# A change to a kernel

A Trainium2 kernel in Tile. Each change is traced through the code before it is run; then its result is given, and at the end why.

## The inputs

From the reference program:

~~~python
D_MODEL = 1024
BATCH = 1
SEQ = 512
DEPTH = 2
GRID_W = 64
CTX_LEN = 256
N_BRANCH = 4
BRANCH_W = D_MODEL // 4
HEAD_DIM = 64
MLA_HEADS = 4
MLA_NOPE = 64
MLA_ROPE = 32
MLA_V = 64
MLA_Q_RANK = 256
MLA_KV_RANK = 128
SWA_Q_HEADS = 4
SWA_KV_HEADS = 2
WINDOW = 128
SWA_BLOCK = 128
AXA_Q_HEADS = 4
AXA_KV_HEADS = 2
LRU_WIDTH = BRANCH_W
LRU_BLOCKS = 4
LRU_BLOCK = LRU_WIDTH // LRU_BLOCKS
LRU_C = 8.0
CONV_W = 4
CONV_LEFT = 2
Q_BLOCK = 128
ROPE_THETA = 10000.0
RMS_EPS = 1e-6
NEG_INF = -1e30
IN_SIZES = (MLA_Q_RANK, MLA_KV_RANK, MLA_ROPE,
            SWA_Q_HEADS * HEAD_DIM, SWA_KV_HEADS * HEAD_DIM, SWA_KV_HEADS * HEAD_DIM,
            AXA_Q_HEADS * HEAD_DIM, AXA_KV_HEADS * HEAD_DIM, AXA_KV_HEADS * HEAD_DIM,
            LRU_WIDTH,
            N_BRANCH * BRANCH_W,
            N_BRANCH * D_MODEL)
IN_COLS = sum(IN_SIZES)
kernel_name = 'hybrid_parallel_mla_swa_axial_rglru_dit'
~~~

The reference program's inputs, by name, type and shape:

~~~text
x: float32 [1, 512, 1024]
c: float32 [1, 1024]
ctx: float32 [1, 256, 1024]
c_ctx: float32 [1024]
w_mod: float32 [2, 1024, 3072]
b_mod: float32 [2, 3072]
norm_w: float32 [2, 1024]
w_in: float32 [2, 1024, 6816]
mla_cq_norm: float32 [2, 256]
mla_ckv_norm: float32 [2, 128]
mla_w_uq: float32 [2, 256, 384]
mla_w_ukv: float32 [2, 128, 512]
mla_q_norm: float32 [2, 96]
mla_k_norm: float32 [2, 96]
swa_q_norm: float32 [2, 64]
swa_k_norm: float32 [2, 64]
swa_sink: float32 [2, 4]
axa_q_norm: float32 [2, 64]
axa_k_norm: float32 [2, 64]
lru_conv_w: float32 [2, 4, 256]
lru_conv_b: float32 [2, 256]
lru_w_r: float32 [2, 2, 4, 64, 64]
lru_b_r: float32 [2, 2, 256]
lru_w_i: float32 [2, 2, 4, 64, 64]
lru_b_i: float32 [2, 2, 256]
lru_lambda: float32 [2, 2, 256]
w_branch: float32 [2, 4, 256, 1024]
w_out: float32 [2, 1024, 1024]
~~~

## The kernel

This version passes the check below. Parts that the changes do not touch are left out, as marked.

~~~python
import numpy as np
import concourse.bass as bass
from concourse import mybir
from concourse.masks import make_identity
F32 = mybir.dt.float32
F32R = mybir.dt.float32r
BF16 = mybir.dt.bfloat16
AF = mybir.ActivationFunctionType
ALU = mybir.AluOpType
AX = mybir.AxisListType
PSUM = bass.MemoryType.PSUM
DRAM = bass.MemoryType.DRAM
DEPTH, D, SEQ, CTX, GRID_W = 2, 1024, 512, 256, 64
TOK = SEQ + CTX
NXT, NT = SEQ // 128, TOK // 128
KT = D // 128
EPS = 1e-6
MLA, SWA, AXA, LRU = 0, 1, 2, 3
# ... lines 19 to 21 left out
RV_MQ, RV_MK, RV_SQ, RV_SK, RV_AQ, RV_AK, RV_SINK, RV_N = 0, 96, 192, 256, 320, 384, 448, 452
TB_CH, TB_SH, TB_CM, TB_SM, TB_N = 0, 256, 512, 640, 768
def slot_names():
    s = []
    for j in range(2):
        s += [('lru', j, h) for h in range(2)]
# ... lines 28 to 34 stand in the diff
        s += [('mrg', f, h) for h in range(2)]
    for b in range(4):
        s += [('br', b, fp) for fp in range(4)]
    for f in range(8):
        s += [('out', f, h) for h in range(2)]
    return {n: i for i, n in enumerate(s)}
SLOT = slot_names()
NS = len(SLOT)
def body(tc, xT, c2, ccol, wmod, wmod0, pvec, rvec, tabs, wall, out):
# ... lines 44 to 47 left out
    with st:
        cst = st.enter_context(tc.tile_pool(name="cst", bufs=1))
        wp = st.enter_context(tc.tile_pool(name="wp", bufs=5))
        sb = st.enter_context(tc.tile_pool(name="sb", bufs=1))
        tp = st.enter_context(tc.tile_pool(name="tp", bufs=2))
        dp = st.enter_context(tc.tile_pool(name="dp", bufs=1, space=DRAM))
        pg = st.enter_context(tc.tile_pool(name="pg", bufs=2, space=PSUM))
        ps = st.enter_context(tc.tile_pool(name="ps", bufs=1, space=PSUM))
# ... lines 56 to 62 stand in the diff
            return sb.tile([128, TOK], F32, name=name, tag="g3", bufs=4)
        def gt3(name):
            return sb.tile([128, TOK], F32, name=name, tag="gt", bufs=3)
        def gps(name):
            return pg.tile([128, 512], F32, name=name, tag="g")
        def tps(name):
            return pt.tile([128, 512], F32, name=name, tag="t")
# ... lines 70 to 96 left out
        with contextlib.nullcontext():
# ... lines 98 to 110 left out
            for n in (15, 13, 11, 9, 7, 5, 3, 1):
                dve.tensor_tensor(out=ab, in0=ab, in1=u, op=ALU.mult)
                dve.tensor_scalar(out=ab, in0=ab, scalar1=1.0 / n, scalar2=None, op0=ALU.add)
            dve.scalar_tensor_tensor(out=ab, in0=ab, scalar=2.0, in1=s, op0=ALU.mult, op1=ALU.mult)
            dve.tensor_tensor(out=ab, in0=ab, in1=r, op=ALU.add)
            dve.tensor_scalar(out=sp2, in0=ab, scalar1=2.0, scalar2=None, op0=ALU.mult)
# ... lines 117 to 134 stand in the diff
            t = cst.tile([128, 16], F32, name="scol")
            th = tp.tile([128, 16], F32, name="scolt", tag="sm5")
            sp.dma_start(out=t, in_=ccol)
            act.activation(out=th, in_=t, func=AF.Tanh, scale=0.5)
            act.activation(out=th, in_=th, func=AF.Identity, scale=0.5, bias=half_b[:, 0:1])
# ... lines 140 to 163 left out
        def scale1(l, f):
            if 8 <= f < 16:
                k = f - 8
                dve.tensor_scalar(out=s1[l][:, k, :], in0=mod[l][:, f, :], scalar1=1.0,
                                  scalar2=pv[:, PV_NORM + 8 * l + k:PV_NORM + 8 * l + k + 1],
                                  op0=ALU.add, op1=ALU.mult)
# ... lines 170 to 176 stand in the diff
                act.activation(out=th, in_=th, func=AF.Identity, scale=0.5, bias=half_b[:, 0:1])
                dve.tensor_tensor(out=t, in0=t, in1=th, op=ALU.mult)
                ts.append(t)
            return ts
        def modvec(l, f, sc, tile_fn, both=True):
            w = tile_fn(f"wm{l}_{f}")
# ... lines 183 to 186 left out
            for i in range(2 if both else 1):
                dst = junk if (both and i == 0) else w
# ... lines 189 to 198 left out
        SEGS = [(0, SEQ), (SEQ, CTX)]
        def sumsq(xk, k, state):
# ... lines 201 to 203 left out
            else:
                sq = p4("sq")
                act.activation(out=sq[:, :TOK], in_=xk, func=AF.Square)
                pool.tensor_tensor(out=state['acc'], in0=state['acc'], in1=sq[:, :TOK], op=ALU.add)
        def rstd_bcast(state):
            acc = state['acc']
# ... lines 210 to 223 left out
            h = sb.tile([128, 2, TOK], F32R, name=f"hx{l}_{k}", tag="hx", bufs=8)
# ... lines 225 to 232 left out
        def fgemm(l, key, hx, segs):
            ws = [wload(l, key + (h,)) for h in range(2)]
            res = []
            for o, n in segs:
                p = gps("fg")
                for k in range(KT):
                    w = ws[k // 4]
                    c = (k % 4) * 128
                    mm3(p[:, :n], (w[0][:, c:c + 128], w[1][:, c:c + 128]),
                        (hx[k][:, 0, o:o + n], hx[k][:, 1, o:o + n]), k == 0, k == KT - 1)
                res.append(p)
            return res
        def tload(l, g, n=256):
            return [wload(l, (g, i), 2 * n) for i in range(4)]
        def tgemm(p, ws, n, hx, t):
# ... lines 248 to 255 stand in the diff
        def head_norm(raw, T, H, Dh, gain, rope):
            G = T * H
            N = G * Dh
            r3 = raw.rearrange("p (g d) -> p g d", g=G)
            sq = tp.tile([128, 512], F32, name="hn_sq", tag="sa", bufs=1)
            act.activation(out=sq[:, :N], in_=raw, func=AF.Square)
            ss = tp.tile([128, 8], F32, name="hn_ss", tag="hss", bufs=3)
# ... lines 263 to 266 left out
            if rope is not None:
# ... lines 268 to 271 left out
                tail = r3[:, :, Dh - R:Dh].rearrange("p (t h) d -> p t h d", t=T)
# ... lines 273 to 275 left out
                sinb = sin.rearrange("p (t d) -> p t d", t=T).unsqueeze(2).to_broadcast([128, T, H, R])
                pool.tensor_tensor(out=v2[:, :, :, :hR], in0=tail[:, :, :, hR:], in1=sinb[:, :, :, :hR], op=ALU.mult)
                pool.tensor_tensor(out=v2[:, :, :, hR:], in0=tail[:, :, :, :hR], in1=sinb[:, :, :, hR:], op=ALU.mult)
                dve.tensor_tensor(out=v1, in0=tail, in1=cosb, op=ALU.mult)
                dve.tensor_tensor(out=tail, in0=v1, in1=v2, op=ALU.add)
        def raw_tile(name):
# ... lines 282 to 300 stand in the diff
            rope = lambda t: (cosh[:, t * 64:t * 64 + 128], sinh[:, t * 64:t * 64 + 128], 64) if t < NXT else None
            def kv_tail(ta, kr):
                tk = slice(ta * 128, ta * 128 + 256)
                kd = tp.tile([128, 512], F32, name="kdup", tag="sb", bufs=1)
                dve.tensor_copy(out=kd.rearrange("p (g e d) -> p g e d", g=4, e=2),
                                in_=kr.rearrange("p (g d) -> p g d", g=4).unsqueeze(2).to_broadcast([128, 4, 2, 64]))
                tr = gps("kt")
                for e in range(2):
                    for j in range(2):
                        c = (2 * j + e) * 128
                        pe.transpose(tr[:, c:c + 128], kd[:, (2 * e + j) * 128:(2 * e + j) * 128 + 128], ident)
                for j in range(2):
                    src = tr[:, j * 256:j * 256 + 256]
                    act.activation(out=kT[j][:, 0, tk], in_=src, func=AF.Copy)
                    dve.tensor_tensor(out=kT[j][:, 1, tk], in0=src, in1=kT[j][:, 0, tk].bitcast(F32), op=ALU.subtract)
            def q_tail(ta, qr):
                tk = slice(ta * 128, ta * 128 + 256)
                tr = gps("qt")
                for e in range(2):
                    for j in range(2):
                        c = (2 * j + e) * 128
                        pe.transpose(tr[:, c:c + 128], qr[:, (2 * e + j) * 128:(2 * e + j) * 128 + 128], ident)
                for j in range(2):
                    src = tr[:, j * 256:j * 256 + 256]
                    act.activation(out=qT[j][0:64, 0, tk], in_=src[0:64], func=AF.Copy)
                    act.activation(out=qT[j][64:128, 1, tk], in_=src[64:128], func=AF.Copy)
                    dve.tensor_tensor(out=qT[j][64:128, 0, tk], in0=src[0:64],
# ... lines 328 to 361 stand in the diff
                pend.pop(0)()
        def attn_pair(smm, t0, nl, scale, negsink, sink, v, vh, done):
            L = (nl + 2) * 128
            c0 = 512 - 128 * nl
# ... lines 366 to 414 left out
        def gqa_attn(j, t, qT, kT, v, y, window, negsink, sink):
            tq = slice(t * 128, t * 128 + 128)
            if t >= NXT:
                t0, nl = 0, 0
            elif window:
                t0 = max(t - 1, 0)
                nl = min(t + 1, NXT - 1) - t0 + 1
            else:
                t0, nl = 0, NXT
            def smm(o, i, k0, n):
                masks = []
                if window and k0 < SEQ:
                    masks = [(a, b) for a, b in ((t - 1, 0), (t + 1, 128)) if t0 <= a < t0 + nl]
                for w in range(2):
                    pe.matmul(out=o, lhsT=qT[j][:, i, tq], rhs=kT[j][:, w, k0:k0 + n], start=(w == 0),
                              stop=(w == 1 and not masks), skip_group_check=True)
                for e, (a, b) in enumerate(masks):
                    pe.matmul(out=o[:, (a - t0) * 128:(a - t0) * 128 + 128], lhsT=identb, rhs=maskb[:, b:b + 128],
                              start=False, stop=(e == len(masks) - 1), skip_group_check=True)
            def done(o):
# ... lines 435 to 457 stand in the diff
            kro = tp.tile([128, NT, 32], F32, name="kro", tag="kro", bufs=1)
            def tail(ta, raw, m, isq):
                tk = slice(ta * 128, ta * 128 + 256)
                tr = gps("ct")
                M = m // 128
                for kk in range(M):
                    for e in range(2):
                        pe.transpose(tr[:, (2 * kk + e) * 128:(2 * kk + e) * 128 + 128],
                                     raw[:, e * m + kk * 128:e * m + kk * 128 + 128], ident)
                for kk in range(M):
                    src = tr[:, kk * 256:kk * 256 + 256]
                    g = pv[:, PV_CQ + 2 * l + kk:PV_CQ + 2 * l + kk + 1] if isq else pv[:, PV_CKV + l:PV_CKV + l + 1]
                    hi, lo = (cqT[0][:, kk, tk], cqT[1][:, kk, tk]) if isq else (ckT[:, 0, tk], ckT[:, 1, tk])
# ... lines 471 to 519 stand in the diff
                    for e in range(2):
                        pe.transpose(tr[0:96, (2 * h + e) * 128:(2 * h + e) * 128 + 128],
                                     raw[:, (2 * e + h) * 96:(2 * e + h) * 96 + 96], ident)
# ... lines 523 to 536 stand in the diff
                for e in range(2):
                    act.activation(out=k4[:, e, :, 0:64], in_=p4d[:, e, 0], func=AF.Copy)
# ... lines 539 to 559 stand in the diff
                c = (k % 4) * 128
                for j in range(2):
                    w = ws[j][k // 4]
                    for (o, n), p in zip(SEGS, zs[j]):
                        mm3(p[:, :n], (w[0][:, c:c + 128], w[1][:, c:c + 128]),
                            (hx[k][:, 0, o:o + n], hx[k][:, 1, o:o + n]), k == 0, k == KT - 1)
            X12 = []
            for j in range(2):
# ... lines 568 to 573 left out
                for (o, n), p in zip(SEGS, z):
                    dve.tensor_scalar(out=u[:, o:o + n], in0=p[:, :n], scalar1=cw(2),
                                      scalar2=pv[:, PV_CB + 2 * l + j:PV_CB + 2 * l + j + 1], op0=ALU.mult, op1=ALU.add)
                    for tap, a, b, c, d in ((0, 2, n, 0, n - 2), (1, 1, n, 0, n - 1), (3, 0, n - 1, 1, n)):
                        dve.scalar_tensor_tensor(out=u[:, o + a:o + b], in0=p[:, c:d], scalar=cw(tap),
# ... lines 579 to 585 stand in the diff
                cs = slice(512 * d, 512 * d + 512)
                raw = g3("lgr")[:, :512]
# ... lines 588 to 599 stand in the diff
                    def gate(g, dst):
                        w = (wh, wl)
                        c = (4 * d + 2 * g + j) * 128
                        for o, n in SEGS:
                            p = tps("lg")
                            mm3(p[:, :n], (w[0][:, c:c + 128], w[1][:, c:c + 128]), (X2[:, 0, o:o + n], X2[:, 1, o:o + n]), True, True)
                            act.activation(out=dst[:, o:o + n], in_=p[:, :n], func=AF.Tanh, scale=0.5,
                                           bias=hb[:, 8 * g + ci:8 * g + ci + 1])
# ... lines 608 to 619 left out
                    if d == 0:
                        dve.tensor_tensor_scan(out=H[:, SEQ:], data0=T3[:, SEQ:], data1=T4[:, SEQ:], initial=0.0,
                                               op0=ALU.mult, op1=ALU.add)
                        dve.tensor_tensor_scan(out=H[:, :SEQ], data0=T3[:, :SEQ], data1=T4[:, :SEQ],
                                               initial=H[:, TOK - 1:TOK], op0=ALU.mult, op1=ALU.add)
                    else:
# ... lines 626 to 641 stand in the diff
            for j in range(2):
# ... lines 643 to 678 stand in the diff
            for o, n in segs:
                p = gps("og")
                for k in range(KT):
                    w = ws[k // 4]
# ... lines 683 to 689 left out
        sc = cond()
# ... lines 691 to 699 left out
        for l in range(DEPTH):
            last = l == DEPTH - 1
            segs = SEGS[:1] if last else SEGS
            qtiles = [0, 1, 2, 3] if last else [4, 5, 0, 1, 2, 3]
            hx = []
            for k in range(KT):
                if l == 0:
                    if k % 4 == 0:
                        modvec_pe(0, 2 + k // 4, scol)
                    modvec(0, k, sc, big)
                hx.append(make_hx(l, k, xt[k // 2][:, k % 2, :], rb))
# ... lines 711 to 743 stand in the diff
                t = big(f"xn{l}{fp}")
                n0 = segs[-1][0] + segs[-1][1]
                for e in range(2):
                    xr = g3("xr")
                    sp.dma_start(out=xr[:, :n0], in_=(xT if l == 0 else xs)[fp][:, e, :n0])
                    f = 2 * fp + e
                    p = outproj(l, f, mix, segs)
# ... lines 751 to 756 stand in the diff
                    sp.dma_start(out=out[fp], in_=t[:, :, :SEQ])
                else:
                    sp.dma_start(out=xs[fp], in_=t)
                nxt.append(t)
# ... lines 761 to 778 left out
    return np.ascontiguousarray(np.concatenate(parts, axis=1))
def _layout(i):
# ... lines 781 to 794 left out
    wall = np.zeros((DEPTH, NS, 128, 512), f)
# ... lines 796 to 811 left out
    wb = i['w_branch'].reshape(DEPTH, 4, 2, 128, 4, 2, 128)
    for b in range(4):
        for fp in range(4):
            wall[:, SLOT[('br', b, fp)]] = wb[:, b, :, :, fp].transpose(0, 2, 3, 1, 4).reshape(DEPTH, 128, 512)
    uq = i['mla_w_uq'].reshape(DEPTH, 2, 128, 2, 192)
# ... lines 817 to 823 stand in the diff
                for e in range(2):
                    c = (2 * g + j) * 128 + e * 64
                    wall[:, SLOT[('lg', d)], e * 64:e * 64 + 64, c:c + 64] = i[name][:, d, 2 * j + e]
    ccol = np.stack([i['c'][0], i['c_ctx']]).reshape(2, KT, 128).transpose(2, 1, 0).reshape(128, 16)
    wmod0 = i['w_mod'][0].reshape(KT, 128, 6, 512).transpose(2, 1, 0, 3).reshape(6, 128, 4096)
    return [xc, c2, ccol, wmod, wmod0, pvec, rvec, _tables(), wall]
def kernel(**inputs):
# ... lines 831 to 836 left out
    for name, a in zip(names, _layout({k: np.asarray(v) for k, v in inputs.items()})):
        a = np.ascontiguousarray(a)
        arrays[f"in_{name}_dram"] = a
        args.append(nc.dram_tensor(f"in_{name}_dram", a.shape, mybir.dt.from_np(a.dtype), kind="ExternalInput").ap())
    args.append(nc.dram_tensor("out_0_dram", (4, 128, 2, SEQ), F32, kind="ExternalOutput").ap())
# ... lines 842 to 846 left out
~~~

## The check

Each version is built for the chip and then run in the instruction-level simulator with its race detector on. The run must end, and the outputs must be finite and agree with the reference within bounds. A version can fail by a data race, a semaphore race, a deadlock, NaN or inf, wrong values, a read of memory that it has not written, or a refusal by the build. The simulator fills memory that was never written with NaN and refuses most reads of bytes that still belong to an earlier tile. Tile gives a tile its slot at its first write; tiles of one tag take their slots in the order in which the code first writes them, while other ready work may be reordered; a deadlock over slots is found when the kernel is built. The race detector takes semaphore waits and drains, with what follows from them, as order. Queue order serves between TensorE's matmuls and transposes, except in the row-tile case below; on another engine it does not order a compute instruction's write after an earlier compute instruction's read, whatever the distance. It also counts as data races, when nothing orders them, two engines on one PSUM bank and 32-partition quadrant, reads included; two matmuls from different row tiles of one tiling mode into one bank and quadrant; and two Pool instructions in which different Q7 cores both read or both write the same 16 partitions, the cores being counted from each operand's start partition. A wait on an engine's compute instruction covers its earlier compute instructions. Most reads of SBUF or PSUM bytes last written under another tensor's name are refused, padding included.

## Change 1, to the kernel above

~~~diff
--- before.py
+++ after.py
@@ -28,7 +28,7 @@
     for g in ('sq', 'skv', 'aq', 'akv', 'cq', 'ckv'):
         s += [(g, i) for i in range(4)]
     s += [('lg', h) for h in range(2)]
-    s += [('uq', hp) for hp in range(2)] + [('ukv',)]
+    s += [('uq', hp) for hp in range(2)] + [('ukv', hp) for hp in range(2)]
     for f in range(8):
         s += [('gate', f, h) for h in range(2)]
     for f in range(32):
@@ -56,7 +56,7 @@
         pt = st.enter_context(tc.tile_pool(name="pt", bufs=2, space=PSUM))
         pv_ = st.enter_context(tc.tile_pool(name="pv", bufs=1, space=PSUM))
         def big(name, dt=F32):
-            return sb.tile([128, 2, TOK], dt, name=name, tag="b6", bufs=11)
+            return sb.tile([128, 2, TOK], dt, name=name, tag="b6", bufs=15)
         def p4(name, dt=F32):
             return sb.tile([128, 1024], dt, name=name, tag="p4", bufs=2)
         def g3(name):
@@ -117,18 +117,17 @@
             dve.tensor_scalar(out=sp4, in0=ab, scalar1=-4.0, scalar2=None, op0=ALU.mult)
             dve.tensor_scalar(out=hb, in0=pv[:, PV_BR:PV_BR + 16], scalar1=0.5, scalar2=None, op0=ALU.mult)
         def wload(l, key, n=512):
-            rw = wp.tile([128, 512], F32, name="wraw", tag="wr", bufs=2)
-            lo = wp.tile([128, 512], F32R, name="wlo", tag="wl", bufs=4)
-            raw = rw[:, :n]
+            raw = wp.tile([128, 512], F32, name="wraw", tag="wr", bufs=2)[:, :n]
             sp.dma_start(out=raw, in_=wall[l, SLOT[key], :, :n])
             hi = wp.tile([128, 512], F32R, name="whi", tag="wh", bufs=4)
+            lo = wp.tile([128, 512], F32R, name="wlo", tag="wl", bufs=4)
             act.activation(out=hi[:, :n], in_=raw, func=AF.Copy)
             pool.tensor_tensor(out=lo[:, :n], in0=raw, in1=hi[:, :n].bitcast(F32), op=ALU.subtract)
             return hi, lo
         def mm3(o, a, b, first, last):
-            pe.matmul(out=o, lhsT=a[0], rhs=b[0], start=first, stop=False)
-            pe.matmul(out=o, lhsT=a[1], rhs=b[0], start=False, stop=False)
-            pe.matmul(out=o, lhsT=a[0], rhs=b[1], start=False, stop=last)
+            pe.matmul(out=o, lhsT=a[0], rhs=b[0], start=first, stop=False, skip_group_check=True)
+            pe.matmul(out=o, lhsT=a[1], rhs=b[0], start=False, stop=False, skip_group_check=True)
+            pe.matmul(out=o, lhsT=a[0], rhs=b[1], start=False, stop=last, skip_group_check=True)
         half_b = cst.tile([128, 1], F32, name="half_b")
         dve.memset(half_b, 0.5)
         def silu_col():
@@ -170,7 +169,7 @@
         def cond():
             ts = []
             for i in range(2):
-                t = sb.tile([128, 1024], F32, name=f"sc{i}", tag="y", bufs=4)
+                t = sb.tile([128, 1024], F32, name=f"sc{i}", tag="b6", bufs=15)
                 sp.dma_start(out=t, in_=c2[:, i])
                 th = p4(f"scth{i}")
                 act.activation(out=th, in_=t, func=AF.Tanh, scale=0.5)
@@ -248,8 +247,10 @@
             for k in range(KT):
                 w = ws[k // 2]
                 c = (k % 2) * n
-                mm3(p, (hx[k][:, 0, t * 128:t * 128 + 128], hx[k][:, 1, t * 128:t * 128 + 128]),
-                    (w[0][:, c:c + n], w[1][:, c:c + n]), k == 0, k == KT - 1)
+                for e in range(2):
+                    tk = slice((t + e) * 128, (t + e) * 128 + 128)
+                    mm3(p[:, e * 256:e * 256 + n], (hx[k][:, 0, tk], hx[k][:, 1, tk]),
+                        (w[0][:, c:c + n], w[1][:, c:c + n]), k == 0 and e == 0, k == KT - 1)
         def rstd(ss, H, n):
             pool.tensor_scalar(out=ss[:, :H], in0=ss[:, :H], scalar1=1.0 / n, scalar2=EPS, op0=ALU.mult, op1=ALU.add)
             pool.tensor_tensor(out=ss[:, :H], in0=ss[:, :H], in1=mhalf.to_broadcast([128, H]), op=ALU.pow)
@@ -282,19 +283,23 @@
             return tp.tile([128, 512], F32, name=name, tag="raw", bufs=3)
         tails = []
         LAG = 2
-        def unit(tail, lag=LAG):
+        def unit(tail=lambda: None, lag=LAG):
             tails.append(tail)
             while len(tails) > lag:
                 tails.pop(0)()
         def flush():
             while tails:
                 tails.pop(0)()
+        def run(*lists):
+            steps = [((i + 0.5) / len(x), j, f) for j, x in enumerate(lists) for i, f in enumerate(x)]
+            for _, _, f in sorted(steps, key=lambda e: e[:2]):
+                f()
         PAIRS = (4, 0, 2)
         def split_v(v, ta, p, T=2):
             for e in range(T):
                 act.activation(out=v[:, ta + e, :, 0:64], in_=p[:, e], func=AF.Copy)
                 dve.tensor_tensor(out=v[:, ta + e, :, 64:128], in0=p[:, e], in1=v[:, ta + e, :, 0:64].bitcast(F32), op=ALU.subtract)
-        def gqa_prep(l, hx, qg, kg, gq, gk, qtiles, then, mid):
+        def gqa_prep(l, hx, qg, kg, gq, gk, qtiles):
             qT = [big(f"qT{l}{qg}{j}", F32R) for j in range(2)]
             kT = [big(f"kT{l}{qg}{j}", F32R) for j in range(2)]
             v = big(f"v{l}{qg}", F32R).rearrange("p a b -> p (a b)").rearrange("p (t h d) -> p t h d", t=NT, h=2)
@@ -328,34 +333,29 @@
                                       in1=qT[j][0:64, 0, tk].bitcast(F32), op=ALU.subtract)
                     dve.tensor_tensor(out=qT[j][0:64, 1, tk], in0=src[64:128],
                                       in1=qT[j][64:128, 1, tk].bitcast(F32), op=ALU.subtract)
-            w = tload(l, kg)
-            for ta in PAIRS:
+            wt = {}
+            def kv(ta):
+                if kg not in wt:
+                    wt[kg] = tload(l, kg)
                 p = gps("tg")
-                for e in range(2):
-                    tgemm(p[:, e * 256:e * 256 + 256], w, 256, hx, ta + e)
+                tgemm(p, wt[kg], 256, hx, ta)
                 kr = raw_tile("kraw")[:, :256]
                 p3 = p.rearrange("p (t n) -> p t n", t=2)
                 act.activation(out=kr.rearrange("p (t n) -> p t n", t=2), in_=p3[:, :, 0:128], func=AF.Copy)
                 split_v(v, ta, p3[:, :, 128:256].rearrange("p t (h d) -> p t h d", h=2))
                 head_norm(kr, 2, 2, 64, gk, rope(ta))
-                unit(lambda ta=ta, kr=kr: kv_tail(ta, kr))
-            if mid is not None:
-                mid()
-            w = tload(l, qg)
-            for ta in PAIRS:
-                if ta not in qtiles:
-                    continue
+                unit(lambda: kv_tail(ta, kr))
+            def q(ta):
+                if qg not in wt:
+                    wt[qg] = tload(l, qg)
                 p = gps("tg")
-                for e in range(2):
-                    tgemm(p[:, e * 256:e * 256 + 256], w, 256, hx, ta + e)
+                tgemm(p, wt[qg], 256, hx, ta)
                 qr = raw_tile("qraw")
                 act.activation(out=qr, in_=p, func=AF.Copy)
                 head_norm(qr, 2, 4, 64, gq, rope(ta))
-                def tail(ta=ta, qr=qr):
-                    q_tail(ta, qr)
-                    if ta == 2:
-                        then(qT, kT, v)
-                unit(tail)
+                unit(lambda: q_tail(ta, qr))
+            steps = [lambda ta=ta: kv(ta) for ta in PAIRS] + [lambda ta=ta: q(ta) for ta in PAIRS if ta in qtiles]
+            return steps, (qT, kT, v)
         pend = []
         def attn_flush():
             while pend:
@@ -435,23 +435,20 @@
                 tm = tp.tile([128, 256], F32, name="pvt", tag="pvt", bufs=1)
                 act.activation(out=tm[0:64, 0:128], in_=o[64:128, 0:128], func=AF.Copy)
                 act.activation(out=tm[64:128, 0:128], in_=o[0:64, 128:256], func=AF.Copy)
-                dve.tensor_tensor(out=y[0:64, j, tq], in0=o[0:64, 0:128], in1=tm[0:64, 0:128], op=ALU.add)
-                dve.tensor_tensor(out=y[64:128, j, tq], in0=o[64:128, 128:256], in1=tm[64:128, 0:128], op=ALU.add)
+                dve.tensor_tensor(out=tm[0:64, 0:128], in0=o[0:64, 0:128], in1=tm[0:64, 0:128], op=ALU.add)
+                dve.tensor_tensor(out=tm[64:128, 0:128], in0=o[64:128, 128:256], in1=tm[64:128, 0:128], op=ALU.add)
+                pool.tensor_tensor(out=y[:, j, tq], in0=y[:, j, tq], in1=tm[:, 0:128], op=ALU.mult)
             attn_pair(smm, t0, nl, 0.125, negsink, sink, v, j, done)
-        def gqa(l, hx, br, gates, qtiles, rv, before=None):
-            qg, kg, gq, gk = gates
-            y = sb.tile([128, 2, TOK], F32, name=f"y{l}{br}", tag="y", bufs=4)
-            def attend(qT, kT, v):
-                for j in range(2):
-                    for t in qtiles:
-                        sk = ns = None
-                        if br == SWA:
-                            sk = rv[:, RV_SINK + 2 * j:RV_SINK + 2 * j + 2]
-                            ns = rv[:, RV_N + 2 * j:RV_N + 2 * j + 2]
-                        gqa_attn(j, t, qT, kT, v, y, br == SWA, ns, sk)
-                attn_flush()
-            gqa_prep(l, hx, qg, kg, gq, gk, qtiles, attend, before)
-            return y
+        def gqa(l, hx, br, names, qtiles, rv, y):
+            qg, kg, gq, gk = names
+            prep, (qT, kT, v) = gqa_prep(l, hx, qg, kg, gq, gk, qtiles)
+            def step(j, t):
+                sk = ns = None
+                if br == SWA:
+                    sk = rv[:, RV_SINK + 2 * j:RV_SINK + 2 * j + 2]
+                    ns = rv[:, RV_N + 2 * j:RV_N + 2 * j + 2]
+                gqa_attn(j, t, qT, kT, v, y, br == SWA, ns, sk)
+            return prep, [lambda j=j, t=t: step(j, t) for j in range(2) for t in qtiles]
         def mla_c(l, hx, qtiles):
             cqT = [big(f"cqT{l}{i}", F32R) for i in range(2)]
             ckT = big(f"ckT{l}", F32R)
@@ -471,49 +468,46 @@
                     act.activation(out=hi, in_=src, func=AF.Copy, scale=g)
                     dve.scalar_tensor_tensor(out=lo, in0=src, scalar=g, in1=hi.bitcast(F32),
                                              op0=ALU.mult, op1=ALU.subtract)
-            for g, n, m in (('ckv', 160, 128), ('cq', 256, 256)):
+            wt = {}
+            def step(g, n, m, ta):
                 isq = g == 'cq'
-                w = tload(l, g, n)
-                for ta in PAIRS:
-                    if isq and ta not in qtiles:
-                        continue
-                    p = gps("tg")
-                    for e in range(2):
-                        tgemm(p[:, e * 256:e * 256 + n], w, n, hx, ta + e)
-                    p3 = p.rearrange("p (t n) -> p t n", t=2)
-                    raw = raw_tile("craw")[:, :2 * m]
-                    r3 = raw.rearrange("p (t n) -> p t n", t=2)
-                    act.activation(out=r3, in_=p3[:, :, :m], func=AF.Copy)
-                    if not isq:
-                        act.activation(out=kro[:, ta:ta + 2, :], in_=p3[:, :, 128:160], func=AF.Copy)
-                    sq = tp.tile([128, 512], F32, name="hn_sq", tag="sa", bufs=1)
-                    ss = tp.tile([128, 8], F32, name="hn_ss", tag="hss", bufs=3)
-                    act.activation(out=sq[:, :2 * m], in_=raw, func=AF.Square)
-                    dve.reduce_sum(out=ss[:, :2], in_=sq[:, :2 * m].rearrange("p (t n) -> p t n", t=2), axis=AX.X)
-                    rstd(ss, 2, m)
-                    dve.tensor_tensor(out=r3, in0=r3, in1=ss[:, :2].unsqueeze(2).to_broadcast([128, 2, m]), op=ALU.mult)
-                    unit(lambda ta=ta, raw=raw, m=m, isq=isq: tail(ta, raw, m, isq))
-            return cqT, ckT, kro
-        def mla_pair(l, hp, cqT, ckT, kro, qtiles, rv, wukv, y):
-            wuq = wload(l, ('uq', hp), 384)
+                if g not in wt:
+                    wt[g] = tload(l, g, n)
+                p = gps("tg")
+                tgemm(p, wt[g], n, hx, ta)
+                p3 = p.rearrange("p (t n) -> p t n", t=2)
+                raw = raw_tile("craw")[:, :2 * m]
+                r3 = raw.rearrange("p (t n) -> p t n", t=2)
+                act.activation(out=r3, in_=p3[:, :, :m], func=AF.Copy)
+                if not isq:
+                    act.activation(out=kro[:, ta:ta + 2, :], in_=p3[:, :, 128:160], func=AF.Copy)
+                sq = tp.tile([128, 512], F32, name="hn_sq", tag="sa", bufs=1)
+                ss = tp.tile([128, 8], F32, name="hn_ss", tag="hss", bufs=3)
+                act.activation(out=sq[:, :2 * m], in_=raw, func=AF.Square)
+                dve.reduce_sum(out=ss[:, :2], in_=sq[:, :2 * m].rearrange("p (t n) -> p t n", t=2), axis=AX.X)
+                rstd(ss, 2, m)
+                dve.tensor_tensor(out=r3, in0=r3, in1=ss[:, :2].unsqueeze(2).to_broadcast([128, 2, m]), op=ALU.mult)
+                unit(lambda: tail(ta, raw, m, isq))
+            return ([lambda ta=ta: step('ckv', 160, 128, ta) for ta in PAIRS],
+                    [lambda ta=ta: step('cq', 256, 256, ta) for ta in PAIRS if ta in qtiles], (cqT, ckT, kro))
+        def mla_pair(l, hp, cqT, ckT, kro, qtiles, rv, y):
+            wt = {}
             qh, ql, kh, kl = [big(f"m{n}{l}{hp}", F32R) for n in ('qh', 'ql', 'kh', 'kl')]
             v = big(f"mv{l}{hp}", F32R).rearrange("p a b -> p (a b)").rearrange("p (t h d) -> p t h d", t=NT, h=2)
             rope = lambda t: (cosm[:, t * 32:t * 32 + 64], sinm[:, t * 32:t * 32 + 64], 32) if t < NXT else None
-            def attend():
-                for a in range(0, len(qtiles), 2):
-                    for h in range(2):
-                        ta = qtiles[a]
-                        def smm(o, i, k0, n, ta=ta, h=h):
-                            tq = slice((ta + i) * 128, (ta + i) * 128 + 128)
-                            mm3(o, (qh[0:96, h, tq], ql[0:96, h, tq]), (kh[0:96, h, k0:k0 + n], kl[0:96, h, k0:k0 + n]), True, True)
-                        def done(o, ta=ta, h=h):
-                            tm = tp.tile([128, 256], F32, name="pvt", tag="pvt", bufs=1)
-                            me, ot = (slice(0, 64), slice(64, 128)) if h == 0 else (slice(64, 128), slice(0, 64))
-                            act.activation(out=tm[me], in_=o[ot], func=AF.Copy)
-                            dve.tensor_tensor(out=y[me, hp, ta * 128:ta * 128 + 256], in0=o[me], in1=tm[me], op=ALU.add)
-                        attn_pair(smm, 0, NXT if ta < NXT else 0, 96.0 ** -0.5, None, None, v, h, done)
-                attn_flush()
-            def tail(ta, raw, hi, lo, last):
+            def attend(ta, h):
+                def smm(o, i, k0, n):
+                    tq = slice((ta + i) * 128, (ta + i) * 128 + 128)
+                    mm3(o, (qh[0:96, h, tq], ql[0:96, h, tq]), (kh[0:96, h, k0:k0 + n], kl[0:96, h, k0:k0 + n]), True, True)
+                def done(o):
+                    tm = tp.tile([128, 256], F32, name="pvt", tag="pvt", bufs=1)
+                    me, ot = (slice(0, 64), slice(64, 128)) if h == 0 else (slice(64, 128), slice(0, 64))
+                    act.activation(out=tm[me], in_=o[ot], func=AF.Copy)
+                    yy = y[me, hp, ta * 128:ta * 128 + 256]
+                    dve.tensor_tensor(out=tm[me], in0=o[me], in1=tm[me], op=ALU.add)
+                    pool.tensor_tensor(out=yy, in0=yy, in1=tm[me], op=ALU.mult)
+                attn_pair(smm, 0, NXT if ta < NXT else 0, 96.0 ** -0.5, None, None, v, h, done)
+            def tail(ta, raw, hi, lo):
                 tk = slice(ta * 128, ta * 128 + 256)
                 tr = gps("mt")
                 for h in range(2):
@@ -523,14 +517,15 @@
                 src = tr[0:96, :].rearrange("p (h n) -> p h n", h=2)
                 act.activation(out=hi[0:96, :, tk], in_=src, func=AF.Copy)
                 dve.tensor_tensor(out=lo[0:96, :, tk], in0=src, in1=hi[0:96, :, tk].bitcast(F32), op=ALU.subtract)
-                if last:
-                    attend()
-            for ta in PAIRS:
+            def kv(ta):
+                if 'k' not in wt:
+                    wt['k'] = wload(l, ('ukv', hp), 256)
+                w = wt['k']
                 p = gps("ukv")
                 for e in range(2):
                     tk = slice((ta + e) * 128, (ta + e) * 128 + 128)
                     mm3(p[:, e * 256:e * 256 + 256], (ckT[:, 0, tk], ckT[:, 1, tk]),
-                        (wukv[0][:, hp * 256:hp * 256 + 256], wukv[1][:, hp * 256:hp * 256 + 256]), True, True)
+                        (w[0][:, :256], w[1][:, :256]), True, True)
                 p4d = p.rearrange("p (t c h d) -> p t c h d", t=2, c=2, h=2)
                 kr = raw_tile("mkraw")[:, :384]
                 k4 = kr.rearrange("p (t h d) -> p t h d", t=2, h=2)
@@ -539,21 +534,28 @@
                     pool.tensor_copy(out=k4[:, e, :, 64:96], in_=kro[:, ta + e:ta + e + 1, :].to_broadcast([128, 2, 32]))
                 split_v(v, ta, p4d[:, :, 1])
                 head_norm(kr, 2, 2, 96, rv[:, RV_MK:RV_MK + 96], rope(ta))
-                unit(lambda ta=ta, kr=kr: tail(ta, kr, kh, kl, False))
-                if ta not in qtiles:
-                    continue
+                unit(lambda: tail(ta, kr, kh, kl))
+            def q(ta):
+                if 'q' not in wt:
+                    wt['q'] = wload(l, ('uq', hp), 384)
+                w = wt['q']
                 p = gps("uq")
                 for e in range(2):
                     tk = slice((ta + e) * 128, (ta + e) * 128 + 128)
                     for kk in range(2):
                         mm3(p[:, e * 192:e * 192 + 192], (cqT[0][:, kk, tk], cqT[1][:, kk, tk]),
-                            (wuq[0][:, kk * 192:kk * 192 + 192], wuq[1][:, kk * 192:kk * 192 + 192]), kk == 0, kk == 1)
+                            (w[0][:, kk * 192:kk * 192 + 192], w[1][:, kk * 192:kk * 192 + 192]), kk == 0, kk == 1)
                 qr = raw_tile("mqraw")[:, :384]
                 act.activation(out=qr, in_=p[:, 0:384], func=AF.Copy)
                 head_norm(qr, 2, 2, 96, rv[:, RV_MQ:RV_MQ + 96], rope(ta))
-                unit(lambda ta=ta, qr=qr: tail(ta, qr, qh, ql, ta == 2))
+                unit(lambda: tail(ta, qr, qh, ql))
+            prep = []
+            for ta in PAIRS:
+                prep.append(lambda ta=ta: kv(ta))
+                if ta in qtiles:
+                    prep.append(lambda ta=ta: q(ta))
+            return prep, [lambda ta=ta, h=h: attend(ta, h) for ta in qtiles[::2] for h in range(2)]
         def lru(l, hx):
-            y = sb.tile([128, 2, TOK], F32, name=f"y{l}{LRU}", tag="y", bufs=4)
             ws = [[wload(l, ('lru', j, h)) for h in range(2)] for j in range(2)]
             zs = [[mk("lz") for _ in SEGS] for mk in (gps, tps)]
             for k in range(KT):
@@ -579,7 +581,7 @@
                                                  in1=u[:, o + a:o + b], op0=ALU.mult, op1=ALU.add)
                 act.activation(out=X2[:, 0, :], in_=u, func=AF.Copy)
                 pool.tensor_tensor(out=X2[:, 1, :], in0=u, in1=X2[:, 0, :].bitcast(F32), op=ALU.subtract)
-            return y, X12
+            return X12
         def lru_scan(l, y, X12):
             wl, wh = p4("lgl", F32R), p4("lgh", F32R)
             for d in range(2):
@@ -588,12 +590,14 @@
                 sp.dma_start(out=raw, in_=wall[l, SLOT[('lg', d)]])
                 act.activation(out=wh[:, cs], in_=raw, func=AF.Copy)
                 pool.tensor_tensor(out=wl[:, cs], in0=raw, in1=wh[:, cs].bitcast(F32), op=ALU.subtract)
-            for j in range(2):
+            X34 = {}
+            def step(j, d):
                 X1, X2 = X12[j]
                 u = X1[:, 0, :]
-                X3 = big(f"lx3_{l}{j}")
-                X4 = big(f"lx4_{l}{j}")
-                for d in range(2):
+                if d == 0:
+                    X34[j] = big(f"lx3_{l}{j}"), big(f"lx4_{l}{j}")
+                X3, X4 = X34[j]
+                if True:
                     T1, T2, T3, T4 = X1[:, 1, :], X3[:, 0, :], X3[:, 1, :], X4[:, 0, :]
                     H = y[:, j, :] if d == 0 else X4[:, 1, :]
                     ci = 4 * l + 2 * d + j
@@ -626,16 +630,13 @@
                         dve.tensor_tensor_scan(out=H[:, ::-1], data0=T3[:, ::-1], data1=T4[:, ::-1], initial=0.0,
                                                op0=ALU.mult, op1=ALU.add)
                         dve.tensor_tensor(out=y[:, j, :], in0=y[:, j, :], in1=H, op=ALU.add)
-        def gate(l, br, hx, y, segs):
-            N = segs[-1][0] + segs[-1][1]
-            for j in range(2):
-                z = fgemm(l, ('gate', 2 * br + j), hx, segs)
-                t = gt3("gt")
-                for (o, n), p in zip(segs, z):
-                    act.activation(out=t[:, o:o + n], in_=p[:, :n], func=AF.Tanh, scale=0.5)
-                    dve.scalar_tensor_tensor(out=t[:, o:o + n], in0=t[:, o:o + n], scalar=1.0, in1=p[:, :n],
-                                             op0=ALU.add, op1=ALU.mult)
-                unit(lambda j=j, t=t: pool.tensor_tensor(out=y[:, j, :N], in0=t[:, :N], in1=y[:, j, :N], op=ALU.mult))
+            return [lambda j=j, d=d: step(j, d) for j in range(2) for d in range(2)]
+        def gate(l, br, j, hx, dst, segs):
+            z = fgemm(l, ('gate', 2 * br + j), hx, segs)
+            for (o, n), p in zip(segs, z):
+                act.activation(out=dst[:, o:o + n], in_=p[:, :n], func=AF.Tanh, scale=0.5)
+                dve.scalar_tensor_tensor(out=dst[:, o:o + n], in0=dst[:, o:o + n], scalar=1.0, in1=p[:, :n],
+                                         op0=ALU.add, op1=ALU.mult)
         def ysplit(l, br, y, segs):
             hi, lo = big(f"yh{l}{br}", F32R), big(f"yl{l}{br}", F32R)
             N = segs[-1][0] + segs[-1][1]
@@ -643,36 +644,41 @@
                 act.activation(out=hi[:, j, :N], in_=y[:, j, :N], func=AF.Copy)
                 dve.tensor_tensor(out=lo[:, j, :N], in0=y[:, j, :N], in1=hi[:, j, :N].bitcast(F32), op=ALU.subtract)
             return hi, lo
-        def merge(l, fp, hx, yb, segs, order, extra):
+        def merge(l, b, first, hx, yb, segs, acc, mix, extra):
             N = segs[-1][0] + segs[-1][1]
-            acc = [g3("acc") for f in range(2)]
-            for bi, b in enumerate(order):
-                w = None
-                for f in range(2):
-                    z = fgemm(l, ('mrg', b * 8 + fp * 2 + f), hx, segs)
-                    if w is None:
-                        w = wload(l, ('br', b, fp))
-                    t = gt3("mt")
-                    for (o, n), p in zip(segs, z):
-                        act.activation(out=t[:, o:o + n], in_=p[:, :n], func=AF.Tanh, scale=0.5)
-                    for o, n in segs:
-                        p = tps("pj")
-                        for kk in range(2):
-                            c = (f * 2 + kk) * 128
-                            mm3(p[:, :n], (w[0][:, c:c + 128], w[1][:, c:c + 128]),
-                                (yb[b][0][:, kk, o:o + n], yb[b][1][:, kk, o:o + n]), kk == 0, kk == 1)
-                        dst = acc[f][:, o:o + n] if bi == 0 else t[:, o:o + n]
-                        dve.scalar_tensor_tensor(out=dst, in0=t[:, o:o + n], scalar=1.0, in1=p[:, :n],
-                                                 op0=ALU.add, op1=ALU.mult)
-                    extra()
-                    if bi:
-                        pool.tensor_tensor(out=acc[f][:, :N], in0=acc[f][:, :N], in1=t[:, :N], op=ALU.add)
-            mk = (lambda n: sb.tile([128, 2, TOK], F32R, name=n, tag="y", bufs=4)) if fp < 2 else (lambda n: big(n, F32R))
-            hi, lo = mk(f"mh{l}{fp}"), mk(f"ml{l}{fp}")
-            for f in range(2):
-                act.activation(out=hi[:, f, :N], in_=acc[f][:, :N], func=AF.Copy)
-                dve.tensor_tensor(out=lo[:, f, :N], in0=acc[f][:, :N], in1=hi[:, f, :N].bitcast(F32), op=ALU.subtract)
-            return hi, lo
+            wb = {}
+            def step(f):
+                fp, e = f // 2, f % 2
+                z = fgemm(l, ('mrg', b * 8 + f), hx, segs)
+                if e == 0:
+                    wb[0] = wload(l, ('br', b, fp))
+                    if first:
+                        acc[fp] = big(f"acc{l}{fp}")
+                w = wb[0]
+                a = acc[fp][:, e, :]
+                t = gt3("mt")
+                for (o, n), p in zip(segs, z):
+                    act.activation(out=t[:, o:o + n], in_=p[:, :n], func=AF.Tanh, scale=0.5)
+                for o, n in segs:
+                    p = tps("pj")
+                    for kk in range(2):
+                        c = (e * 2 + kk) * 128
+                        mm3(p[:, :n], (w[0][:, c:c + 128], w[1][:, c:c + 128]),
+                            (yb[b][0][:, kk, o:o + n], yb[b][1][:, kk, o:o + n]), kk == 0, kk == 1)
+                    dst = a[:, o:o + n] if first else t[:, o:o + n]
+                    dve.scalar_tensor_tensor(out=dst, in0=t[:, o:o + n], scalar=1.0, in1=p[:, :n],
+                                             op0=ALU.add, op1=ALU.mult)
+                extra()
+                if not first:
+                    pool.tensor_tensor(out=a[:, :N], in0=a[:, :N], in1=t[:, :N], op=ALU.add)
+                if mix is not None:
+                    if e == 0:
+                        mix.append((big(f"mh{l}{fp}", F32R), big(f"ml{l}{fp}", F32R)))
+                    hi, lo = mix[fp]
+                    act.activation(out=hi[:, e, :N], in_=a[:, :N], func=AF.Copy)
+                    dve.tensor_tensor(out=lo[:, e, :N], in0=a[:, :N], in1=hi[:, e, :N].bitcast(F32), op=ALU.subtract)
+                unit()
+            return [lambda f=f: step(f) for f in range(8)]
         def outproj(l, f, mix, segs):
             ws = [wload(l, ('out', f, h)) for h in range(2)]
             res = []
@@ -711,33 +717,60 @@
             rv = tp.tile([128, RV_N + 4], F32, name=f"rv{l}", tag="rv", bufs=1)
             sp.dma_start(out=rv[:, :RV_N], in_=rvec[l])
             dve.tensor_scalar(out=rv[:, RV_N:RV_N + 4], in0=rv[:, RV_SINK:RV_SINK + 4], scalar1=-1.0, scalar2=None, op0=ALU.mult)
-            ys, yb = {}, {}
-            ys[LRU], X12 = lru(l, hx)
-            ys[SWA] = gqa(l, hx, SWA, ('sq', 'skv', rv[:, RV_SQ:RV_SQ + 64], rv[:, RV_SK:RV_SK + 64]), qtiles, rv,
-                          lambda: lru_scan(l, ys[LRU], X12))
-            ys[AXA] = gqa(l, hx, AXA, ('aq', 'akv', rv[:, RV_AQ:RV_AQ + 64], rv[:, RV_AK:RV_AK + 64]), qtiles, rv)
-            gate(l, LRU, hx, ys[LRU], segs)
-            gate(l, SWA, hx, ys[SWA], segs)
-            c3 = mla_c(l, hx, qtiles)
-            ys[MLA] = sb.tile([128, 2, TOK], F32, name=f"y{l}{MLA}", tag="y", bufs=4)
-            wukv = wload(l, ('ukv',))
-            mla_pair(l, 0, *c3, qtiles, rv, wukv, ys[MLA])
-            gate(l, AXA, hx, ys[AXA], segs)
-            mla_pair(l, 1, *c3, qtiles, rv, wukv, ys[MLA])
-            gate(l, MLA, hx, ys[MLA], segs)
-            flush()
-            order = (LRU, SWA, AXA, MLA)
-            for b in order:
-                yb[b] = ysplit(l, b, ys[b], segs)
+            N = segs[-1][0] + segs[-1][1]
+            ys = {b: big(f"y{l}{b}") for b in range(4)}
+            yb, acc, mix = {}, {}, []
             todo = []
-            if l == 0:
-                sc = cond()
-                todo = [(0, f) for f in range(16, 24)] + [(1, f) for f in range(24)]
             def extra():
                 if todo:
                     a, f = todo.pop(0)
                     modvec(a, f, sc, p4, both=a == 0 or f < 16)
-            mix = [merge(l, fp, hx, yb, segs, order, extra) for fp in range(4)]
+            def gates(b):
+                def step(j):
+                    gate(l, b, j, hx, ys[b][:, j, :], segs)
+                    unit()
+                return [lambda j=j: step(j) for j in range(2)]
+            def branch(b):
+                yb[b] = ysplit(l, b, ys[b], segs)
+                return merge(l, b, b == SWA, hx, yb, segs, acc, mix if b == LRU else None, extra)
+            sw, sw_at = gqa(l, hx, SWA, ('sq', 'skv', rv[:, RV_SQ:RV_SQ + 64], rv[:, RV_SK:RV_SK + 64]), qtiles, rv, ys[SWA])
+            ax, ax_at = gqa(l, hx, AXA, ('aq', 'akv', rv[:, RV_AQ:RV_AQ + 64], rv[:, RV_AK:RV_AK + 64]), qtiles, rv, ys[AXA])
+            run(sw)
+            run(gates(SWA))
+            run(sw_at, ax + gates(AXA))
+            attn_flush()
+            m1 = branch(SWA)
+            ckv, cq, c3 = mla_c(l, hx, qtiles)
+            run(ckv)
+            run(ax_at, m1[:6] + cq + gates(MLA))
+            attn_flush()
+            m2 = branch(AXA)
+            p0, p0_at = mla_pair(l, 0, *c3, qtiles, rv, ys[MLA])
+            run(p0, m1[6:])
+            flush()
+            run(p0_at, m2[:3])
+            attn_flush()
+            p1, p1_at = mla_pair(l, 1, *c3, qtiles, rv, ys[MLA])
+            run(p1, m2[3:5])
+            flush()
+            run(p1_at, m2[5:])
+            attn_flush()
+            X12 = lru(l, hx)
+            m3 = branch(MLA)
+            scan = lru_scan(l, ys[LRU], X12)
+            run(scan, m3[:5])
+            gl = []
+            for j in range(2):
+                t = gt3("gl")
+                gate(l, LRU, j, hx, t, segs)
+                pool.tensor_tensor(out=ys[LRU][:, j, :N], in0=ys[LRU][:, j, :N], in1=t[:, :N], op=ALU.mult)
+            run(m3[5:])
+            m4 = branch(LRU)
+            if l == 0:
+                sc = cond()
+                todo += [(0, f) for f in range(16, 24)] + [(1, f) for f in range(24)]
+            run(m4)
+            flush()
             nxt = []
             state = {}
             for fp in range(4):
@@ -751,6 +784,8 @@
                     for i, (o, n) in enumerate(segs):
                         dve.scalar_tensor_tensor(out=t[:, e, o:o + n], in0=p[i][:, :n], scalar=mod[l][:, 16 + f, i:i + 1],
                                                  in1=xr[:, o:o + n], op0=ALU.mult, op1=ALU.add)
+                    extra()
+                    extra()
                     if not last:
                         sumsq(t[:, e, :], f, state)
                 if last:
@@ -817,7 +852,9 @@
     for hp in range(2):
         wall[:, SLOT[('uq', hp)], :, :384] = uq[:, :, :, hp].transpose(0, 2, 1, 3).reshape(DEPTH, 128, 384)
     ukv = i['mla_w_ukv'].reshape(DEPTH, 128, 2, 2, 2, 64)
-    wall[:, SLOT[('ukv',)]] = ukv.transpose(0, 1, 2, 4, 3, 5).reshape(DEPTH, 128, 512)
+    ukv = ukv.transpose(0, 1, 2, 4, 3, 5).reshape(DEPTH, 128, 512)
+    for hp in range(2):
+        wall[:, SLOT[('ukv', hp)], :, :256] = ukv[:, :, hp * 256:hp * 256 + 256]
     for d in range(2):
         for g, name in enumerate(('lru_w_r', 'lru_w_i')):
             for j in range(2):
~~~

### Trace

1. Hunks in order.
- Slot names: `('ukv',)` becomes `('ukv', 0)` and `('ukv', 1)`, so NS grows by one.
- Tag `b6` goes from 11 to 15 slots; `cond` moves from tag `y` to `b6`.
- `wload` changes tile order only; `mm3` gains `skip_group_check`.
- `tgemm` does both 128-token halves of one PSUM bank, with one start flag.
- `run` interleaves step lists; `gqa_prep`, `mla_c`, `mla_pair` and `lru_scan` return steps.
- `done` multiplies into a y that already holds the gate; `gate` writes `dst`.
- `merge` goes branch by branch into `acc[fp]` in `b6`; the mix tiles of fp 0 and 1 move to `b6` too.
- The layer body is reordered; `todo` is filled just before `run(m4)`.
- Two `extra()` calls are added per output-projection step; the host layout splits ukv.

2. Space. A `b6` slot is 2·768·4 = 6144 bytes. Before: 11 of `b6` plus 4 of `y` = 92160 bytes per partition. After: 15·6144 = 92160. No printed line keeps tag `y`, so there is no growth.

3. `tgemm`. At k=0, e=0 the start flag is true; at k=0, e=1 it is false. By the Trainium skill's PSUM page, `first_mm` clears the bits of the whole 2 KiB bank on the quadrants written, and a later matmul overwrites where a bit is clear. The e=1 columns 256.. are therefore overwritten first and accumulated from k=1, and no second clear wipes e=0. Correct.

4. ukv. The host writes columns hp·256..+256 of the old matrix to `('ukv', hp)`, columns 0..255. The kernel loads n=256 and reads `w[0][:, :256]`. The same values arrive.

5. Does `done` read y before the gate writes it? SWA: `run(gates(SWA))` precedes `sw_at`. AXA: `gates(AXA)` is in the run before `ax_at`. MLA: `gates(MLA)` is in the `ax_at` run, before `p0_at`. The gate covers 0..N and the q tiles stay inside that range. The Pool operands y and tm are SBUF with equal start partitions; the PSUM read stays on VectorE. LRU's first scan writes `y` before `gl` multiplies it.

6. Slots of `b6`, layer 0. SWA k/v/q 5 + y 1; AXA 5 + y 1: 12. After SWA attention and split: yh/yl 2, AXA 5, y 1, ckT 1 = 9; `m1[:6]` adds acc 3, cq 2, MLA y 1: 15, exact. After AXA attention and its split: 2+1+3+2+1+2 = 11. `p0` with `m1[6:]` adds v, acc3, kh, kl: 15; then qh and ql must wait. Can the release come? The SWA halves are freed by `m1[7]`'s projection matmuls, which come after the q tail in code but do not need qh. The stuck `tr` holds one of two `g` slots, and `fgemm` can pass its two segments through the other. Ready work may be reordered, so those matmuls run and two slots come free. The total then is 2+1+4+2+1+5 = 15. `p1` repeats 15.

7. Later use of `b6`: acc 4, MLA y or its halves, X12 4, X3/X4, LRU y stay at or below 15. In `m4`: mix 8, last acc 1, halves 2, sc 2 = 13. Output projection: mix 8, sc 2, xn 4 = 14.

8. Weight slots, 4 of `wh` and `wl`. `run(p1, m2[3:5])`: keys 0.083, 0.25, ... for `p1` and 0.25, 0.75 for m2, so kv, q, then `m2[3]`. Live there: `wb[0]` from f=2, ukv, uq, plus two `fgemm` loads: five against four. Is that a cycle? The second `fgemm` load waits, but `wb[0]`'s last readers, the f=3 `pj` matmuls, write `tps` tiles in another pool and read only `wb[0]` and `yb`. They do not depend on `fgemm`. Two `t` slots serve the two segments, so `wb[0]` can be released and the load proceeds. `run(p0, m1[6:])` at f=7: ukv's last use, kv(2) at 0.75, sorts before it; live are `wb[0]`, uq and two: four. No cycle shows.

9. The `todo` list. `todo += [(0, f) for f in range(16, 24)] + [(1, f) for f in range(24)]`: 8 + 24 = 32 items. `extra` pops one: `a, f = todo.pop(0)`. Is it called 32 times afterwards? Old code: 4 fp · 4 branches · 2 f = 32 calls, exact. New code: the calls in m1, m2 and m3 of layer 0 run while `todo` is `[]`, because the fill stands after `run(m3[5:])`. `run(m4)` gives 8. The output loop has `extra()` twice per e: 4 · 2 · 2 = 16. Total 24.

10. Which items are popped? m4 trips 1 to 8 take (0,16) to (0,23), in time for layer 0's `mod[l][:, 16 + f, i:i + 1]`. Output trip 1 takes (1,0) and (1,1); trip 8 takes (1,14) and (1,15). Left: (1,16) to (1,23), eight items. The next trip of `for l` executes `todo = []`, and layer 1 never refills since `if l == 0:` guards it. Can other lines supply them? `modvec(0, k, ...)` and `modvec_pe(0, 2 + k // 4, ...)` serve layer 0 only. No printed line drains the list. The lines after `nxt.append(t)` are left out; in the old code the count was exact, so nothing there needed to drain it.

11. The reader. Layer 1, f=0, `p = outproj(l, f, mix, segs)`, then `scalar1`-position operand `mod[l][:, 16 + f, i:i + 1]` with l=1: columns 16..23 of `mod[1]`. The only writer of these is modvec(1, 16..23), which was never issued. The operand is memory that nothing wrote; NaN fill there would go straight into `t` and `out`.

12. Other places. `p4`: `lgl` and `lgh` fill both slots during the scans, and `extra` does nothing then; they are free before `cond`. `sc` is rebound before the first new pop. Closures bind ta through defaults or function arguments.

13. Weighing. The tight slot counts of steps 6 and 8 resolve through reordering, and the build would otherwise object there first. The missing eight modulation columns are certain on every schedule from the printed counts, 24 pops for 32 items; only an unseen drain could undo it. Forecast: the last layer's output projection reads modulation columns that were never written, which would surface as NaN if not caught as such a read.

Verdict before the run: it reads memory that it has not written, or goes out of bounds (chance of passing: 17 in 100).

### Result

The version read memory that it had not written, or went out of bounds.

~~~text
RuntimeError: Attempt to read data for sbuf tensor mod1_103 (id: 16) accessed memory that's uninitialized
~~~

## Trying a fix

Steps 9 to 11 found this fault. The uninitialized `mod1_103` is `mod[1]`: 24 pops leave (1,16) to (1,23) of 32 items unissued. A repair can supply eight more pops within layer 0, clear of the scans that hold both `p4` slots.

~~~diff
--- before.py
+++ after.py
@@ -787,4 +787,5 @@
                     extra()
                     extra()
+                    extra()
                     if not last:
                         sumsq(t[:, e, :], f, state)
~~~

A third `extra()` in each of the eight output-projection trips gives 8 + 8·3 = 32 pops, so (1,23) is issued before layer 1 starts. Layer 1 still finds the list empty. The `b6` total stays at 14 there, since `modvec` takes its tile from `p4`, which serves two such calls per trip already. The risk is a value fault or race in layer 1's output that the missing columns hid. The printed order of gates, merges and tails shows none. Chance of passing: 86 in 100.

The patched version passed the check.

The run confirms that the patched version builds and gives outputs within the bounds; it was not run on a chip. The patch cures the fault: 8 pops in `run(m4)` and 24 in the output loop issue all 32 items, so the gate columns are computed. It takes nothing back from the change, but each output-projection step now carries three `modvec` calls. Which of the change's hunks are needed was not tested.

## Why change 1 failed

The rule comes from the check: most reads of SBUF bytes that nothing wrote are refused. The message names no reader; the likely one is the layer 1 operand `mod[l][:, 16 + f, i:i + 1]` in the output projection. The kernel before the change was protected by filling the list before any merge: 4 · 4 · 2 = 32 calls, all after the fill.

A chip would be harmed (not run): the last layer would scale its projection by whatever those bytes held, since no printed instruction computes the gate.

The trace in hindsight. The forecast was right, and step 9 decided it; steps 10 and 11 followed it to the lost columns and their reader. Recounted, the slot, weight and pop counts hold. Three side remarks are inexact and change nothing. In step 3 the e=1 columns already accumulate within k=0, from the second matmul of `mm3`, not only from k=1. In step 5 ScalarE also reads the PSUM tile `o` in `done`, not VectorE alone. In step 11 the operand is `scalar=` of `scalar_tensor_tensor`, not `scalar1`. Step 10 rested partly on left-out lines after `nxt.append(t)`; the message bears out that nothing there supplied the columns. Steps 6 and 8 leaned on reordering to clear a demand of 17 `b6` slots and five weight tiles. The failing version reached the simulator, and the patched version, which adds only one `extra()` in the output loop, was built with the same tight spots, so no slot deadlock lay there. The passing run shows no second fault.

To carry over. When a change moves the fill of a work list that is drained by one call per step, count the calls that remain after the fill against the items, and check whether the list is cleared before the consumer of the last items.
